# A change to a kernel

A Trainium2 kernel in raw Bass. Each change is traced through the code before it is run; then its result is given, and at the end why.

## The inputs

From the reference program:

~~~python
D_MODEL = 1024
BATCH = 1
SEQ = 256
DEPTH = 1
CHUNK = 64
EPS = 1e-6
GLA_HEADS = 4
GLA_DK = 128
GLA_DV = 128
GLA_LOWRANK = 16
GLA_TAU = 16.0
GLA_QK = GLA_HEADS * GLA_DK
GLA_V = GLA_HEADS * GLA_DV
SGU_GROUPS = 4
SGU_GROUP_DIM = 128
SGU_BLOCK = 128
SGU_W = SGU_GROUPS * SGU_GROUP_DIM
PEER_HEADS = 8
PEER_DKEY = 256
PEER_NKEYS = 128
PEER_TOPK = 16
PEER_EXPERTS = PEER_NKEYS * PEER_NKEYS
PEER_TOKEN_BLOCK = 128
IN_COLS = (GLA_QK, GLA_QK, GLA_V, GLA_V, GLA_LOWRANK, SGU_W, SGU_W, D_MODEL, D_MODEL)
IN_WIDTH = sum(IN_COLS)
ATTN_HEADS = 8
ATTN_QK_DIM = 32
ATTN_V_DIM = 2 * ATTN_QK_DIM
ATTN_WIDTH = ATTN_HEADS * ATTN_V_DIM
Q_BLOCK = 128
SSM_HEADS = 16
SSM_HEAD_DIM = 64
SSM_WIDTH = SSM_HEADS * SSM_HEAD_DIM
SSM_GROUPS = 2
SSM_HEADS_PER_GROUP = SSM_HEADS // SSM_GROUPS
SSM_STATE = 128
CONV_WIDTH = 4
CHUNK_2 = 128
MIX_WIDTH = ATTN_WIDTH + SSM_WIDTH
D_FF = 2816
Q_COLS = ATTN_HEADS * 2 * ATTN_QK_DIM
K_COLS = ATTN_HEADS * 2 * ATTN_QK_DIM
def setup_inputs(seed=0):
    out = dict(first_inputs(seed))
    for name, value in second_inputs(seed + 1).items():
        if name != "x":
            out[name + "_2"] = value
    return out
def setup_inputs(seed=0):
    import zlib
    import numpy as np
    out = dict(_drawn_inputs(seed))
    spreads = {}
    factors = {'gla_norm_g': 7.925,
     'sgu_ln_g': 11.824,
     'sgu_ln_b': 11.82,
     'sgu_b': 8.311,
     'lambda_q1_2': 8.0,
     'lambda_k1_2': 6.248,
     'lambda_k2_2': 45.925,
     'attn_subln_g_2': 3.068,
     'conv_b_2': 3.429,
     'ffn2_post_g_2': 3.571,
     'norm2_g': 2.829}
    for name, (base, spread) in spreads.items():
        noise = np.random.default_rng([zlib.crc32(name.encode()), seed]).standard_normal(out[name].shape)
        drawn = base * np.exp(spread * noise) if base else spread * noise
        out[name] = __import__('jax').numpy.asarray(drawn.astype(out[name].dtype))
    for name, factor in factors.items():
        out[name] = (out[name] * factor).astype(out[name].dtype)
    return out
~~~

## The kernel

This version passes the check below. Parts that the changes do not touch are left out, as marked.

~~~python
import math
from contextlib import ExitStack
import concourse.bass as bass
from concourse import mybir
P = 128
T, D = 256, 1024
NT, NK = T // P, D // P
RING = 3
PART = 1024
ITEM = 2 * PART
NBUF = 3
EPS = 1e-6
GLA_H, GLA_TAU, CH = 4, 16.0, 64
# ... lines 14 to 24 left out
XC = 12
CONVW = 4
NORM_PARTS = [2, 2, 2, 2, 4, 2, 4, 2, 4]
# ... lines 28 to 37 left out
S_WA, S_WB, S_WO, S_WQ, S_EXP = (4 * n for n in (10, 11, 12, 14, 18))
FIRST, BESIDE = 34, 32
EARLY = FIRST + BESIDE
# ... lines 41 to 45 left out
S_FFA = S_EXP + 2 * P
S_MIX = S_FFA + 3 * NF
S_XB, S_AQ, S_AK, S_AV, S_ZZ = (S_MIX + 4 * n for n in (0, 3, 4, 5, 6))
S_WM = S_MIX + 32
S_FFB = S_WM + 8
S_END = S_FFB + 3 * NF
COLS = {}
# ... lines 53 to 55 left out
    COLS[_name] = (_at, _n)
    _at += _n
NCOLS = _at
# ... lines 59 to 69 left out
def _use(*names_who):
    for name, who in names_who:
        USE_PART[name] = _parts - 1
        MAIN.append((name, who))
# ... lines 74 to 99 left out
BY_HALF = (0, 2, 1, 3)
# ... lines 101 to 105 left out
for _h in range(8):
    _part(), _part(main=f"wq{_h}"), _use((f"wq{_h}", "act"))
    if _h:
        _use((f"sc{_h - 1}", "act"))
_use(("sc7", "act"))
assert _parts == S_EXP
for _n in range(EARLY):
    _part(other=("h_done", _n + 1))
for _n in range(EARLY):
    _part(other=("a_used", _n + 1))
assert _parts == S_LATE and BESIDE % FOUR == 0 and EARLY % UN == 0 and (P - 2 - EARLY) % UN == 0
_part(other=("h_done", EARLY + 1)), _part(other=("h_done", EARLY + 2))
# ... lines 118 to 124 stand in the diff
        _part(), _part(other=("gu_done", base + f + 2)), _part(other=("fa_used", (NF - 1) * (base > 0) + f + 1))
    _part(main=last + "3")
    _use(*[(f"{last}{i}", "dve") for i in range(4)])
assert _parts == S_FFA
FFA_COUNT = _counted
_feed_forward(0, "fa")
_use(("dt", "dve"))
for _j in range(3):
    _by_feature(f"xb{2 * _j}", f"xb{2 * _j + 1}", "act", "act")
_use(("cum", "act"), *[(f"ss{i}", "act") for i in range(4)])
_by_feature("aq0", "aq1", "dve", "dve")
_use(("cb", "dve"), *[(f"ss{i}", "act") for i in range(4, 8)])
_by_feature("ak0", "ak1", "dve", "dve")
_use(*[(f"at{i}", "dve") for i in range(16)])
# ... lines 139 to 171 left out
STREAMS = {"n1": (0, "norm1"), "ya": (0, "gla"), "yb": (4, None), "mg": (0, None), "n2": (0, "norm2"),
# ... lines 173 to 180 left out
    return sum(1 for _, e in MAIN[:i + 1] if e == who)
def program(nc, x, panels1, experts, ffa, panels2, ffb, cols, conv_cols, w_low, w_gate_up, w_sgu, k12, w_dt,
# ... lines 183 to 191 left out
    with ctx:
        def sb(name, shape, dt=f32):
            return ctx.enter_context(nc.sbuf_tensor(name, shape, dt))
        def sem(name):
            return ctx.enter_context(nc.semaphore(name))
# ... lines 197 to 200 left out
        X = sb("X", [P, NT, D])
# ... lines 202 to 206 left out
        ident = sb("ident", [P, P])
        iota = HAl[:, 0, 0:P]
        C = sb("C", [P, NCOLS])
        small = sb("small", [P, 24])
        nst = small[:, 0:20].rearrange("p (a n) -> p a n", a=2)
        warm = small[:, 20:24]
        ps = ctx.enter_context(nc.psum_tensor("ps", [P, 8, 512], f32))
# ... lines 214 to 218 left out
        class Cut:
            def __init__(self, at=0):
                self.at = at
            def __call__(self, *dims):
                n = math.prod(dims)
                v = arena[:, self.at:self.at + n]
                self.at += n
                assert self.at <= P * T - 64, self.at
                if len(dims) == 2:
                    v = v.rearrange("p (a b) -> p a b", a=dims[0])
                if len(dims) == 3:
                    v = v.rearrange("p (a b c) -> p a b c", a=dims[0], b=dims[1])
                return v
# ... lines 232 to 234 left out
        cut = Cut()
        XN = cut(NT, D)
        Kk, V, R, SU, SV = (cut(NT, 512) for _ in range(5))
        GA, GB = cut(NT, D), cut(NT, D)
# ... lines 239 to 243 left out
        cut = Cut(QP_AT)
        QP = cut(16, T)
        cut = Cut(CONST_AT)
        MDEC, WG, ALR = cut(P), cut(512), cut(T)
        C2 = cut(2)
        KS = cut(2, P)
# ... lines 250 to 255 stand in the diff
        WB1 = cut(NBUF * PART // 2).bitcast(bf16).rearrange("p (b n) -> p b n", b=NBUF)
        IOTA = cut(P)
        cut = Cut(EARLY * T)
# ... lines 259 to 266 left out
        cut = Cut(EARLY * T)
# ... lines 268 to 275 left out
        cut = Cut()
        XN2 = cut(NT, D)
        XRAW = cut(XC, T + CONVW - 1)
        XBC = cut(XC, T)
        Z = cut(NT, D)
# ... lines 281 to 285 left out
        YOFF = cut(D)
# ... lines 287 to 296 left out
        AMAX, ASUM = cut(16, 2), cut(16, 2)
        PG = cut(D)
# ... lines 299 to 303 left out
        AT = Cut(2048)(24, P)
        at_aout = 2048 + XC * (T + CONVW - 1) + XC * T + 2048 + 2048 + 1024 + 4096 + 6144
        TA = [TA0, Cut(at_aout)(SSM_H, P)]
        W = [XN2.rearrange("p a b -> p (a b)").rearrange("p (h s) -> p h s", h=SSM_H), TA0]
        XDS = Cut(2048)(D)
        ASQ = prf[:, 3072:4096].rearrange("p (t n) -> p t n", t=NT)
# ... lines 310 to 315 stand in the diff
        slot_ready = [sem(f"slot_ready{s}") for s in range(RING)]
        part_hi, part_lo, part_used = sem("part_hi"), sem("part_lo"), sem("part_used")
        raw_used, xt_hi, xt_lo, xt_b = sem("raw_used"), sem("xt_hi"), sem("xt_lo"), sem("xt_b")
        x_in = [sem(f"x_in{tt}") for tt in range(NT)]
        cols_in, low_in, consts_in, rows_in = sem("cols_in"), sem("low_in"), sem("consts_in"), sem("rows_in")
        final_in, post_in, mix_in, out_done = sem("final_in"), sem("post_in"), sem("mix_in"), sem("out_done")
        pool_const, pool_const2 = sem("pool_const"), sem("pool_const2")
        dve_step, act_step, dve_hidden = sem("dve_step"), sem("act_step"), sem("dve_hidden")
        main_done = sem("main_done")
        main_read = {"act": sem("main_read_act"), "dve": sem("main_read_dve")}
# ... lines 326 to 332 stand in the diff
        ya_ready, vn_ready, yb_ready, merged, masked = (sem("ya_ready"), sem("vn_ready"), sem("yb_ready"),
                                                        sem("merged"), sem("masked"))
        top_shift, top_exp, sel_ready = sem("top_shift"), sem("top_exp"), sem("sel_ready")
        hot_ready, one_ready, one_scaled = sem("hot_ready"), sem("one_ready"), sem("one_scaled")
        beside_ones, beside_done = sem("beside_ones"), sem("beside_done")
        gate_mm, gate_out, gate_mul = sem("gate_mm"), sem("gate_out"), sem("gate_mul")
        h_sum, gate_sum = sem("h_sum"), sem("gate_sum")
        h_done, gelu_done, a_ready, a_used = sem("h_done"), sem("gelu_done"), sem("a_ready"), sem("a_used")
        small_split = sem("small_split")
        gu_done, silu_done, fa_ready, fa_used = sem("gu_done"), sem("silu_done"), sem("fa_ready"), sem("fa_used")
        dt_abs, dt_ln, ad_ready = sem("dt_abs"), sem("dt_ln"), sem("ad_ready")
        xraw_in, conv_out, conv_silu = sem("xraw_in"), sem("conv_out"), sem("conv_silu")
        lam_sum, lam_exp = sem("lam_sum"), sem("lam_exp")
        att_max, att_exp, att_a, att_y = sem("att_max"), sem("att_exp"), sem("att_a"), sem("att_y")
        ta_ready, xd_ready, xskip_ready, xds_ready = (sem("ta_ready"), sem("xd_ready"), sem("xskip_ready"),
                                                      sem("xds_ready"))
        w_ready, ssm_gated, ssm_sq, ssm_y = sem("w_ready"), sem("ssm_gated"), sem("ssm_sq"), sem("ssm_y")
        def bank(name):
            return ps[:, MAIN_AT[name] % 4]
# ... lines 352 to 356 left out
        def read_out(eng, name):
            i = MAIN_AT[name]
            who = MAIN[i][1]
            eng.wait_ge(main_read[who], reads_upto(i, who))
# ... lines 361 to 420 left out
        block = ctx.enter_context(nc.Block())
        @block.sync
# ... lines 423 to 429 stand in the diff
                    sp.wait_ge(raw_used, item - RAW2 + 1)
                else:
                    p = 2 * (item if item < RAW2 else item - 2) + 1
                    sp.wait_ge(part_lo, p + 1)
            def load(item, src):
                before = before_in(ITEM_SLOT, item)
                if before is not None:
                    wait_item_used(before)
                sp.dma_start(raw[:, ITEM_SLOT[item], :], src).then_inc(slot_ready[ITEM_SLOT[item]], 16)
            for j in range(EXP0):
                load(j, panels1[j])
            def stream(item0, count, src, split0):
                for j in range(RING):
                    if item0 == I_PRE and ITEM_SLOT[item0 + j] == SPARE_SLOT:
                        sp.wait_ge(gate_mm, T // ONES)
                    load(item0 + j, src[j])
                turns = (count - RING) // RING
                with sp.Fori(0, turns, 1) as i:
                    for s in range(RING):
                        sp.wait_ge(part_lo, i * (2 * RING) + (split0 + 2 * s + 2))
                        slot = ITEM_SLOT[item0 + s]
                        sp.dma_start(raw[:, slot, :], src[i * RING + (RING + s)]).then_inc(slot_ready[slot], 16)
# ... lines 452 to 457 left out
            with sp.Fori(0, BESIDE // 4 - 1, 1) as i:
                for s in range(2):
                    slot = ITEM_SLOT[I_G + s]
                    sp.wait_ge(part_lo, i * 4 + (S_G + 2 * s + 2))
                    sp.dma_start(raw[:, slot, :], beside[i * 2 + (2 + s)]).then_inc(slot_ready[slot], 16)
            stream(I_PRE, P - EARLY // 2, experts[EARLY // 2:], S_PRE)
            sp.dma_start(FG, row_post[0:1, :].broadcast_to([P, D])).then_inc(final_in, 16)
# ... lines 465 to 468 left out
            for tt, (done, n) in enumerate(((x_half, 4), (x_new, 6))):
                sp.wait_ge(done, n)
                sp.dma_start(out[0, P * tt:P * tt + P, :], X[:, tt, :]).then_inc(out_done, 16)
            sp.wait_ge(out_done, 16 * NT)
        @block.gpsimd
        def _(pool):
            pool.iota(IOTA, pattern=[[1, P]], base=0, channel_multiplier=0,
                      allow_small_or_imprecise_dtypes=True).then_inc(pool_const, 1)
            pool.memset(ident[:, :], 0.0).then_inc(pool_const, 1)
# ... lines 478 to 493 left out
            for g in range(4):
                pool.affine_select(out=WS[:, g, 0:CH], in_=WS[:, g, 0:CH], compare_op=ALU.is_ge, fill=0.0,
                                   base=CH - 1, pattern=[[0, CH]], channel_multiplier=-1).then_inc(masked, 1)
            pool.wait_ge(merged, 4)
            pool.memset(G[:, FIRST:EARLY, :], 1.0).then_inc(beside_ones, 1)
# ... lines 499 to 501 left out
            pool.wait_ge(x_new, 2)
# ... lines 503 to 525 left out
            for c in range(2):
                xs = XS[:, c, :].rearrange("p (h n) -> p h n", h=SSM_H)
                pool.tensor_tensor(XD[:, c, :].rearrange("p (h n) -> p h n", h=SSM_H), xs,
                                   DT[:, c, :].unsqueeze(2).broadcast_to([P, SSM_H, SSM_P]), ALU.mult)\
                    .then_inc(xd_ready, 1)
            pool.wait_ge(xd_ready, 2)
            for c in range(2):
                xs = XS[:, c, :].rearrange("p (h n) -> p h n", h=SSM_H)
                pool.tensor_tensor(xs, xs, SMALL[:, 2, :].unsqueeze(2).broadcast_to([P, SSM_H, SSM_P]), ALU.mult)\
                    .then_inc(xskip_ready, 1)
            read_out(pool, "cum")
            pool.tensor_tensor(XDS.rearrange("p (h n) -> p h n", h=SSM_H),
                               XD[:, 0, :].rearrange("p (h n) -> p h n", h=SSM_H),
                               ECUM[:, 2, :].unsqueeze(2).broadcast_to([P, SSM_H, SSM_P]), ALU.mult)\
# ... lines 540 to 546 stand in the diff
                        pe.wait_ge(*waits(j))
                    four = list(enumerate(srcs[4 * j:4 * j + 4]))
# ... lines 549 to 554 stand in the diff
                return [src[:, tt, P * k:P * k + P] for k in range(n) for tt in range(NT)]
            def products(out, stationary, moving, w_moving, start, stop):
                (xh, xl, x3), (wh, wl) = (stationary, moving) if w_moving else (moving, stationary)
# ... lines 558 to 590 left out
            def v_part(outs, p, acts, start, stop, order=range(4)):
                last = []
                for i in order:
                    tt, hf = i // 2, i % 2
                    t, c = slice(P * tt, P * tt + P), slice(512 * hf, 512 * hf + 512)
                    last.append(products(outs[i], tuple(a[:, t] for a in acts),
                                         (whi[:, buf(p), c], wlo[:, buf(p), c]), True, start, stop))
                return last
            def hidden_acts(b):
                return HAh[:, b], HAl[:, b], HAh[:, b]
# ... lines 601 to 673 left out
            for tt in range(NT):
                claim(pe, f"d{tt}")
                pe.matmul(bank(f"d{tt}"), MDEC, L[:, tt, :], start=True, stop=True).then_inc(main_done, 1)
# ... lines 677 to 728 left out
            transposes("mg", tiles(XN, NK), waits=lambda j: (merged, 2 + j // 2 * 2))
# ... lines 730 to 797 left out
            exps = [bank(f"ex{i}") for i in range(4)]
            def expert(n, u, b):
                pe.wait_ge(part_lo, n * 2 + (S_EXP + 3))
                pe.wait_ge(h_sum, n + (1 - EARLY))
                hidden_wide(u, b)
                output(n, u + 1, n * 2 + (S_EXP + 4), b)
# ... lines 804 to 810 stand in the diff
                else:
                    last[-1].then_inc(a_used, 1)
            for i in range(4):
                claim(pe, f"ex{i}")
            for n in range(UN):
                output(n, S_PRE + n, S_PRE + n + 1, n % 2, start=(n == 0))
            with pe.Fori(1, EARLY // UN, 1) as i:
# ... lines 818 to 822 left out
            with pe.Fori(0, (P - 2 - EARLY) // UN, 1) as i:
                for s in range(UN):
                    expert(i * UN + (EARLY + s), S_LATE + 2 + 2 * s, s % 2)
            output(P - 2, S_EXP + 2 * P - 2, S_EXP + 2 * P - 1, 0)
            output(P - 1, S_EXP + 2 * P - 1, S_EXP + 2 * P, 1, stop=True)
            def feed_forward(s0, base, outs):
# ... lines 829 to 836 left out
                def down(f, p, lo, b, start=False, stop=False):
                    pe.wait_ge(part_lo, lo)
                    pe.wait_ge(fa_ready, f + (fb + 1))
                    last = v_part([bank(name) for name in outs], p, hidden_acts(b), start, stop)
# ... lines 841 to 843 left out
                    else:
                        last[-1].then_inc(fa_used, 1)
# ... lines 846 to 851 stand in the diff
                for f in range(2):
                    chunk(f, f, start=(f == 0))
                with pe.Fori(1, (NF - 2) // 2, 1) as i:
                    for s in range(2):
# ... lines 856 to 865 stand in the diff
            for k in range(NK):
                chunk_in(k)
                c = slice(SSM_H * k, SSM_H * k + P)
                last = products(bank("dt")[:, 0:T], (HAh[:, 0, c], HAl[:, 0, c]),
                                (XTh[:, k], XTl[:, k], XTh[:, k]), False, k == 0, k == NK - 1)
            last.then_inc(main_done, 1)
            by_feature(["xb0"], S_XB)
            read_out(pe, "dt")
            t_claim(pe, "dtt", 0)
            for tt in range(NT):
                last = pe.transpose(t_bank("dtt", 0)[:, SSM_H * tt:SSM_H * tt + SSM_H],
                                    DTT[0:SSM_H, P * tt:P * tt + P], ident[0:SSM_H, 0:SSM_H])
# ... lines 878 to 880 left out
            transposes("xs", [XBC[:, k, P * tt:P * tt + P] for k in range(8) for tt in range(NT)],
                       waits=lambda j: (conv_silu, j + 1))
# ... lines 883 to 937 left out
            transposes("pt", [PR[:, h // 2, 2 * (h % 2), P * j:P * j + P] for h in range(AT_H) for j in range(3)],
                       waits=lambda j: (att_a, (4 * j + 3) // 6 + 1))
# ... lines 940 to 945 left out
            read_out(pe, "av1")
            for tt in range(NT):
                claim(pe, f"ao{tt}")
                for h in range(AT_H):
                    for j in range(tt + 1):
                        last = pe.matmul(bank(f"ao{tt}")[:, AT_V * h:AT_V * h + AT_V], AT[:, 3 * h + tt + j, :],
# ... lines 952 to 954 left out
            transposes("att", tiles(AOUT, 4))
            t_read_all(pe, "att", 2)
            names = [f"wm{i}" for i in range(4)]
            raw_panel(names, [RAW2, RAW2 + 1], [MIXA[:, k] for k in range(4)])
            pe.wait_ge(ssm_y, 1)
# ... lines 960 to 966 stand in the diff
        def _(act):
            steps = [0]
            parts = [0]
            def split_to(p):
                for q in range(parts[0], p + 1):
                    round_part(act, q)
                parts[0] = max(parts[0], p + 1)
# ... lines 974 to 977 left out
            def take(name):
                split_to(limit(USE_PART[name]))
                act.wait_ge(main_done, MAIN_AT[name] + 1)
                return bank(name)
            def after(name):
                split_to(limit(USE_PART[name]))
                read_out(act, name)
# ... lines 985 to 987 left out
            def link(ins):
                steps[0] += 1
                ins.then_inc(act_step, 1)
                act.wait_ge(act_step, steps[0])
# ... lines 992 to 1003 stand in the diff
                act.activation(warm[:, i:i + 1], ident[:, 0:1], ACT.Sqrt)
            def head_root(i, n):
                act.wait_ge(head_ms, i + 1)
                act.activation(hst[:, i % 2, 1, 0:n], hst[:, i % 2, 0, 0:n], ACT.Sqrt).then_inc(head_sd, 1)
            def turned(stage, pairs, dst, gain=None):
                for j in t_mine(1, stage, pairs):
                    turned_pair(stage, j)
                    for q in range(2):
                        k = 2 * j + q
                        last = act.activation(dst[:, k, :], t_bank(stage, j)[:, T * q:T * q + T], ACT.Copy,
                                              scale=1.0 if gain is None else gain(k))
                    last.then_inc(t_read[1], 1)
            def stream_hi(stage):
                c0, gain = STREAMS[stage]
                for j in range(dict(TSTAGES)[stage]):
                    turned_pair(stage, j)
                    for q in range(2):
                        k = 2 * j + q
                        last = act.activation(XTh[:, c0 + k, :], t_bank(stage, j)[:, T * q:T * q + T], ACT.Copy,
                                              scale=col(gain, k) if gain else 1.0)
                    last.then_inc(xt_hi, 1)
            act.dma_start(WG[0:LOWR + 1, :], w_gate_up).then_inc(consts_in, 16)
            act.dma_start(KS, k12).then_inc(consts_in, 16)
            act.dma_start(LNG, row_ln[0:1, :].broadcast_to([P, 512])).then_inc(rows_in, 16)
            act.dma_start(LNB, row_ln[1:2, :].broadcast_to([P, 512])).then_inc(rows_in, 16)
            act.dma_start(WS, w_sgu).then_inc(rows_in, 16)
# ... lines 1030 to 1036 stand in the diff
            link(act.activation(ZA, ZA, ACT.Exp, scale=-1.0))
            act.activation(ZA, ZA, ACT.Ln, bias=1.0).then_inc(gla_ln, 1)
            act.wait_ge(gla_l, 1)
# ... lines 1040 to 1063 left out
            tiles = [X[:, tt, :] for tt in range(NT)]
# ... lines 1065 to 1103 left out
            def gate_copy(g, b):
                act.wait_ge(gate_mm, g + 1)
                src = ps[:, 4 + 2 * b:6 + 2 * b, :].rearrange("p k (j c) -> p c (k j)", j=4)
                act.activation(G[:, EARLY:, bass.ds(g * ONES, ONES)], src[:, EARLY:], ACT.Copy).then_inc(gate_out, 1)
# ... lines 1108 to 1129 left out
            def expert_gelu(n, b):
                act.wait_ge(h_sum, n + (1 - EARLY))
                act.activation(HID[:, b, :], HID[:, b, :], ACT.Gelu_apprx_tanh).then_inc(gelu_done, 1)
# ... lines 1133 to 1143 left out
            with act.Fori(1, (P - 2 - EARLY) // UN, 1) as i:
                for s in range(UN):
                    n, p = i * UN + (EARLY + s), S_LATE + 2 + 2 * s
# ... lines 1147 to 1152 left out
            parts[0] = S_EXP + 2 * P - 2
            split_to(S_EXP + 2 * P - 2)
            expert_gelu(P - 2, 0)
            split_to(S_EXP + 2 * P - 1)
# ... lines 1157 to 1164 stand in the diff
            act.dma_start(SMALL, row_small.rearrange("(o a) n -> o a n", o=1).broadcast_to([P, 3, SSM_H]))\
# ... lines 1166 to 1172 stand in the diff
                    act.activation(HID[:, b, :], HID[:, b, :], ACT.Silu).then_inc(silu_done, 1)
                used = NF - 1 if base else 0
                counted = FFB_COUNT if base else FFA_COUNT
# ... lines 1176 to 1179 left out
                with act.Fori(1, NF // 2 - 1, 1) as i:
                    for s in range(2):
                        f, p = i * 2 + s, s0 + 2 + 3 * s
                        for j in range(3):
# ... lines 1184 to 1187 left out
                            elif j == 1:
                                act.wait_ge(gu_done, f + (base + 1))
# ... lines 1190 to 1206 left out
            norm_stats(5, tiles, [lambda: act.wait_ge(x_half, 2), lambda: act.wait_ge(x_new, 4)])
            act.dma_start(PG, row_post[2:3, :].broadcast_to([P, D])).then_inc(post_in, 16)
# ... lines 1209 to 1281 left out
            for tt in range(NT):
                act.wait_ge(ssm_gated, tt + 1)
                for g in range(2):
                    c = slice(512 * g, 512 * g + 512)
                    last = act.activation(SSQ[:, tt, c], XS[:, tt, c], ACT.Square,
                                          accum_out=hst[:, 3 % 2, 0, 2 * tt + g:2 * tt + g + 1])
            last.then_inc(ssm_sq, 1)
            head_root(2, 16)
            turned("att", 2, MIXA, lambda k: col("subln"))
# ... lines 1291 to 1299 stand in the diff
        @block.vector
        def _(dve):
            steps = [0]
            parts = [0]
            def split_to(p):
                for q in range(parts[0], p + 1):
                    if not pooled(q):
                        rest_part(dve, q)
                parts[0] = max(parts[0], p + 1)
# ... lines 1309 to 1322 left out
            def link(ins):
                steps[0] += 1
                ins.then_inc(dve_step, 1)
                dve.wait_ge(dve_step, steps[0])
            def read_done(ins):
                ins.then_inc(main_read["dve"], 1)
            def norm_mean(i, parts):
                dve.wait_ge(norm_sq, sum(NORM_PARTS[:i + 1]))
                src = nst[:, i % 2, 0:2]
                if parts == 4:
                    s = nst[:, i % 2, 0:4].rearrange("p (t h) -> p t h", t=2)
                    src = nst[:, i % 2, 4:6]
                    link(dve.tensor_tensor(src, s[:, :, 0], s[:, :, 1], ALU.add))
                dve.tensor_scalar(nst[:, i % 2, 4:6], src, 1.0 / D, EPS, ALU.mult, ALU.add).then_inc(norm_ms, 1)
            def norm_root(i, gain=1.0):
                dve.wait_ge(norm_sd, i + 1)
                link(dve.reciprocal(nst[:, i % 2, 8:10], nst[:, i % 2, 6:8]))
                if gain != 1.0:
                    link(dve.tensor_scalar(nst[:, i % 2, 8:10], nst[:, i % 2, 8:10], gain, None, ALU.mult))
            def pre_norm(i, dst):
                norm_mean(i, 2)
                norm_root(i)
# ... lines 1345 to 1362 stand in the diff
            def head_scale(i, n, width, gain=1.0):
                dve.tensor_scalar(hst[:, i % 2, 0, 0:n], hst[:, i % 2, 0, 0:n], 1.0 / width, EPS, ALU.mult, ALU.add)\
                   .then_inc(head_ms, 1)
                dve.wait_ge(head_sd, i + 1)
                link(dve.reciprocal(hst[:, i % 2, 1, 0:n], hst[:, i % 2, 1, 0:n]))
                if gain != 1.0:
                    link(dve.tensor_scalar(hst[:, i % 2, 1, 0:n], hst[:, i % 2, 1, 0:n], gain, None, ALU.mult))
                return hst[:, i % 2, 1, 0:n]
            def turned(stage, pairs, dst, gain=None):
# ... lines 1372 to 1381 left out
            def stream_lo(stage):
                c0, gain = STREAMS[stage]
                for j in range(dict(TSTAGES)[stage]):
                    turned_pair(stage, j)
                    dve.wait_ge(xt_hi, STREAM_AT[stage] + j + 1)
                    for q in range(2):
                        k = 2 * j + q
                        last = dve.scalar_tensor_tensor(XTl[:, c0 + k, :], t_bank(stage, j)[:, T * q:T * q + T],
                                                        col(gain, k) if gain else 1.0,
                                                        XTh[:, c0 + k, :].bitcast(f32), ALU.mult, ALU.subtract)
                    last.then_inc(xt_lo, 1)
                    if stage in B_STREAMS:
                        k = c0 + 2 * j
                        dve.tensor_copy(XB1[:, k:k + 2, :], XTh[:, k:k + 2, :].bitcast(f32)).then_inc(xt_b, 1)
            def small_parts(src, n):
                w = src.rearrange("p k c -> p (k c)").unsqueeze(1).broadcast_to([P, n, P])
                hi, lo = (part[:, 0, 0:P * n].rearrange("p (a c) -> p a c", a=n) for part in (HAh, HAl))
                link(dve.tensor_copy(hi, w))
                dve.tensor_tensor(lo, w, hi.bitcast(f32), ALU.subtract).then_inc(small_split, 1)
            for tt in range(NT):
                dve.wait_ge(x_in[tt], 16)
# ... lines 1403 to 1409 stand in the diff
            read_done(dve.tensor_copy(ALR[0:LOWR, :], b[0:LOWR, 0:T]))
            for j in range(2):
# ... lines 1412 to 1414 left out
            for tt in range(NT):
                b = take(f"z{tt}")
                link(dve.tensor_scalar(L[:, tt, :], b, 0.0, None, ALU.min))
                read_done(dve.scalar_tensor_tensor(ZA[:, tt, :], L[:, tt, :], -2.0, b, ALU.mult, ALU.add))
            after("z1")
            dve.sem_inc(gla_abs, 1)
# ... lines 1421 to 1443 left out
            dve.sem_inc(gla_state, 1)
# ... lines 1445 to 1465 left out
            dve.tensor_tensor(SV, SV, LNB.unsqueeze(1).broadcast_to([P, NT, 512]), ALU.add).then_inc(vn_ready, 1)
# ... lines 1467 to 1482 left out
            dve.sem_inc(yb_ready, 1)
            stream_lo("ya")
            for name, gate in (("pa", GA), ("pb", GB)):
                for i in range(4) if name == "pa" else BY_HALF:
                    tt, hf = i // 2, i % 2
# ... lines 1488 to 1492 left out
                    if name == "pb" and tt == 1:
                        after(f"pb{i}")
                        for t in range(NT):
                            c = slice(512 * hf, 512 * hf + 512)
                            dve.tensor_tensor(XN[:, t, c], GA[:, t, c], GB[:, t, c], ALU.add).then_inc(merged, 1)
# ... lines 1498 to 1500 left out
            for i in range(4):
                hf, tt = i // 2, i % 2
# ... lines 1503 to 1506 left out
            dve.sem_inc(x_new, 1)
# ... lines 1508 to 1576 left out
            dve.sem_inc(t_read[0], 1)
# ... lines 1578 to 1628 left out
            def early_hidden(n, b, wait_used=True):
                if wait_used:
                    dve.wait_ge(a_used, n - 1)
                dve.tensor_copy(HAh[:, b, :], G[:, n, :]).then_inc(dve_hidden, 1)
                dve.wait_ge(dve_hidden, n + 1)
# ... lines 1634 to 1649 left out
            def expert_gate(n, b):
                dve.wait_ge(gelu_done, n + 1)
                dve.wait_ge(a_ready, n)
                dve.tensor_tensor(HAf, HID[:, b, :], G[:, n, :], ALU.mult).then_inc(dve_hidden, 1)
                dve.wait_ge(dve_hidden, n * 2 + (1 - EARLY))
                dve.wait_ge(a_used, n - 1)
                dve.tensor_copy(HAh[:, b, :], HAf).then_inc(dve_hidden, 1)
                dve.wait_ge(dve_hidden, n * 2 + (2 - EARLY))
                dve.tensor_tensor(HAl[:, b, :], HAf, HAh[:, b, :].bitcast(f32), ALU.subtract).then_inc(a_ready, 1)
# ... lines 1659 to 1664 left out
            with dve.Fori(1, (P - 2 - EARLY) // UN, 1) as i:
                for s in range(UN):
                    n, p = i * UN + (EARLY + s), S_LATE + 2 + 2 * s
# ... lines 1668 to 1674 left out
            parts[0] = S_EXP + 2 * P - 2
            split_to(S_EXP + 2 * P - 2)
            hidden_sum(P - 1, 1)
            expert_gate(P - 2, 0)
# ... lines 1679 to 1720 stand in the diff
                times_up(0, 0, wait_used=False)
                split_to(s0 + 5)
# ... lines 1723 to 1736 left out
                parts[0] = s0 + 3 * NF - 4
# ... lines 1738 to 1740 left out
                gate_add(NF - 1, 1)
                split_to(s0 + 3 * NF - 1)
# ... lines 1743 to 1754 stand in the diff
            pre_norm(5, XN2)
            stream_lo("mix")
# ... lines 1757 to 1760 left out
            link(dve.tensor_tensor(DT, t_bank("dtt", 0)[:, 0:2 * SSM_H].rearrange("p (t h) -> p t h", t=NT),
                                   SMALL[:, 0, :].unsqueeze(1).broadcast_to([P, NT, SSM_H]), ALU.add))
            dve.sem_inc(t_read[T_AT["dtt"] % 2], 1)
# ... lines 1764 to 1767 left out
            dve.tensor_reduce(LS[:, 0:2], lam[:, :, 0, :], AX, ALU.add).then_inc(lam_sum, 1)
# ... lines 1769 to 1821 left out
            def normalise(r):
# ... lines 1823 to 1825 left out
                second = ASUM[:, four, :].rearrange("p (h b) t -> p h b t", b=2)[:, :, 1, :]
# ... lines 1827 to 1844 left out
            for i in range(4):
# ... lines 1846 to 1849 left out
                if i == 1:
                    after("yd1")
                    after("zz3")
                    dve.tensor_tensor(XS[:, 0, :], XS[:, 0, :], Z[:, 0, :], ALU.mult).then_inc(ssm_gated, 1)
# ... lines 1854 to 1863 left out
            link(dve.tensor_tensor(XS[:, 1, :], XS[:, 1, :], YOFF, ALU.add))
            dve.tensor_tensor(XS[:, 1, :], XS[:, 1, :], Z[:, 1, :], ALU.mult).then_inc(ssm_gated, 1)
# ... lines 1866 to 1870 left out
            link(dve.tensor_reduce(hst[:, 2 % 2, 0, 0:16], ASQ.rearrange("p t (h v) -> p (t h) v", h=AT_H), AX, ALU.add))
            rs = head_scale(2, 16, AT_V, 1.0 - LAMBDA_INIT)
            a16 = AOUT.rearrange("p t (h v) -> p (t h) v", h=AT_H)
            dve.tensor_tensor(a16, a16, rs.unsqueeze(2).broadcast_to([P, 16, AT_V]), ALU.mult).then_inc(att_y, 1)
            turned("att", 2, MIXA, lambda k: col("subln"))
            dve.wait_ge(ssm_sq, 1)
            rs = head_scale(3, 4, 512)
# ... lines 1878 to 1888 stand in the diff
    import numpy as np
    import concourse.bacc as bacc
    from concourse.bass_utils import run_bass_kernel_spmd as run
    a = {k: np.asarray(v) for k, v in inputs.items()}
    def items(parts):
        return parts.reshape(-1, 2, P, PART).transpose(0, 2, 1, 3).reshape(-1, P, ITEM)
    def tok(w):
        return items(w.reshape(4, 2, P, 512).transpose(0, 2, 1, 3).reshape(4, P, PART))
    def feat(w):
        return items(w.reshape(NK, P, 4, P).transpose(2, 1, 0, 3).reshape(4, P, PART))
    def wide(w):
        return items(w.reshape(4, P, D))
    def features(v, n):
        return v.reshape(n, P).T
# ... lines 1903 to 1910 left out
    v = a["peer_v"][0].reshape(P, P, D).transpose(1, 0, 2)
    between = np.stack([u[EARLY + 2:], v[EARLY:-2]], axis=1).reshape(-1, P, PART)
    experts = items(np.concatenate([u[:EARLY], v[:EARLY], u[EARLY:EARLY + 2], between, v[-2:]]))
    def ffn(n):
        gu = np.stack([a[f"ffn{n}_w_{w}_2"][0].reshape(NK, P, NF, P).transpose(2, 1, 0, 3).reshape(NF, P, PART)
                       for w in ("gate", "up")], axis=1)
        down = a[f"ffn{n}_w_down_2"][0].reshape(NF, 1, P, D)
        steps = np.concatenate([gu[1:], down[:-1]], axis=1).reshape(-1, P, PART)
# ... lines 1919 to 1922 left out
    p2 += [wide(a["w_out_2"][0][512 * j:512 * j + 512]) for j in range(3)]
    cols = np.concatenate([
# ... lines 1925 to 1931 stand in the diff
        "x": a["x"], "panels1": np.concatenate(p1), "experts": experts, "ffa": ffn(1), "panels2": np.concatenate(p2),
        "ffb": ffn(2), "cols": cols, "conv_cols": conv_cols,
        "w_low": w_in[:, 2048:2064].reshape(NK, P, LOWR).transpose(1, 0, 2),
        "w_gate_up": np.concatenate([a["w_gate_up"][0], a["b_gate"]]),
        "w_sgu": a["sgu_w"][0].transpose(2, 0, 1),
        "k12": np.stack([a["peer_k1"][0].T, a["peer_k2"][0].T], axis=1),
        "w_dt": w2[:, 4096:4112].reshape(NK, P, SSM_H).transpose(1, 0, 2),
        "row_ln": np.concatenate([a["sgu_ln_g"], a["sgu_ln_b"]]),
        "row_post": np.stack([a["final_g"], a["ffn1_post_g_2"][0], a["mix_post_g_2"][0], a["ffn2_post_g_2"][0]]),
# ... lines 1941 to 1951 left out
~~~

## The check

Each version is built for the chip and then run in the instruction-level simulator with its race detector on. The run must end, and the outputs must be finite and agree with the reference within bounds. A version can fail by a data race, a semaphore race, a deadlock, NaN or inf, wrong values, a read of memory that it has not written, or a refusal by the build. The simulator fills memory that was never written with NaN and refuses most reads of bytes that still belong to an earlier tile. The race detector takes semaphore waits and drains, with what follows from them, as order. Queue order serves between TensorE's matmuls and transposes, except in the row-tile case below; on another engine it does not order a compute instruction's write after an earlier compute instruction's read, whatever the distance. It also counts as data races, when nothing orders them, two engines on one PSUM bank and 32-partition quadrant, reads included; two matmuls from different row tiles of one tiling mode into one bank and quadrant; and two Pool instructions in which different Q7 cores both read or both write the same 16 partitions, the cores being counted from each operand's start partition. A wait on an engine's compute instruction covers its earlier compute instructions. Most reads of SBUF or PSUM bytes last written under another tensor's name are refused, padding included.

## Change 1, to the kernel above

~~~diff
--- before.py
+++ after.py
@@ -118,7 +118,7 @@
 for _n in range(EARLY, P - 2):
     _part(other=("h_done", _n + 3)), _part(other=("a_used", _n + 1))
 _part(other=("a_used", P - 1)), _part(main="ex3")
-_use(*[(f"ex{i}", "dve") for i in range(4)])
+_use(*[(f"ex{i}", "dve") for i in BY_HALF])
 def _feed_forward(base, last):
     _part(), _part(other=("gu_done", base + 1))
     for f in range(NF - 1):
@@ -250,6 +250,7 @@
         WL = cut(NK, LOWR)
         DEC = cut(16)
         BNS, MV = cut(NT, 6), cut(NT, 2)
+        FINAL = cut(8)
         assert cut.at <= TAIL_AT
         cut = Cut(TAIL_AT)
         XB1 = cut(NK * T // 2).bitcast(bf16).rearrange("p (k t) -> p k t", k=NK)
@@ -310,6 +311,8 @@
         SSQ = Z
         MIXA = AQ
         HID, HAf = sel[:, 0:2], sel[:, 2]
+        RSB = YOFF[:, 0:T]
+        SQUARES = [Z, Cut(at_aout - 13312)(NT, D)]
         FG = XBC.rearrange("p c t -> p (c t)")[:, 0:D]
         ONE1 = [t[:, SPARE_BUF].rearrange("p (j c) -> p j c", j=ONES) for t in (whi, wlo)]
         ONE2 = raw[:, SPARE_SLOT].rearrange("p (b j c) -> p b j c", b=2, j=ONES)
@@ -326,7 +329,8 @@
         t_done = sem("t_done")
         t_read = [sem("t_read_0"), sem("t_read_1")]
         norm_sq, norm_ms, norm_sd, norm_out = sem("norm_sq"), sem("norm_ms"), sem("norm_sd"), sem("norm_out")
-        x_new, x_half = sem("x_new"), sem("x_half")
+        x_new, x_half, x_piece = sem("x_new"), sem("x_half"), sem("x_piece")
+        yf_ready, rs_ready, rs_spread = sem("yf_ready"), sem("rs_ready"), sem("rs_spread")
         gla_abs, gla_ln, gla_l, gla_e = sem("gla_abs"), sem("gla_ln"), sem("gla_l"), sem("gla_e")
         gla_kd, gla_state = sem("gla_kd"), sem("gla_state")
         head_ms, head_sd = sem("head_ms"), sem("head_sd")
@@ -423,7 +427,8 @@
         def _(sp):
             for tt in range(NT):
                 sp.dma_start(X[:, tt, :], x[0, P * tt:P * tt + P, :]).then_inc(x_in[tt], 16)
-            sp.dma_start(C[:, :], cols).then_inc(cols_in, 16)
+            sp.dma_start(C[:, :], cols[:, 0:NCOLS]).then_inc(cols_in, 16)
+            sp.dma_start(FINAL, cols[:, NCOLS:NCOLS + 8]).then_inc(cols_in, 16)
             sp.dma_start(WL, w_low).then_inc(low_in, 16)
             def wait_item_used(item):
                 if item in (RAW2, RAW2 + 1):
@@ -540,7 +545,7 @@
                 .then_inc(xds_ready, 1)
         @block.tensor
         def _(pe):
-            def transposes(stage, srcs, norm=None, waits=None):
+            def transposes(stage, srcs, norm=None, waits=None, pieces=None):
                 for j in range((len(srcs) + 3) // 4):
                     t_claim(pe, stage, j)
                     if waits is not None:
@@ -549,6 +554,8 @@
                     for n, (q, s) in enumerate(four[0::2] + four[1::2]):
                         if norm is not None and j == 0 and n in (0, 2):
                             pe.wait_ge(norm_out, 2 * norm + n // 2 + 1)
+                        if pieces is not None and j % 2 == 0 and n in (0, 2):
+                            pieces(j + n // 2)
                         last = pe.transpose(t_bank(stage, j)[:, P * q:P * q + P], s, ident[:, :])
                     last.then_inc(t_done, 1)
             def tiles(src, n):
@@ -804,7 +811,7 @@
             def output(n, p, lo, b, start=False, stop=False):
                 pe.wait_ge(part_lo, lo)
                 pe.wait_ge(a_ready, n + 1)
-                last = v_part(exps, p, hidden_acts(b), start, stop)
+                last = v_part(exps, p, hidden_acts(b), start, stop, BY_HALF)
                 if stop:
                     for ins in last:
                         ins.then_inc(main_done, 1)
@@ -846,6 +853,11 @@
                 for name in outs:
                     claim(pe, name)
                 gate_up(0, s0, s0 + 1, 0, wait_bank=base > 0)
+                pe.wait_ge(rs_ready, 2 if base else 1)
+                for tt in range(NT):
+                    last = pe.matmul(bank(outs[3])[:, P * tt:P * tt + P], nst[:, 1, 8 + tt:9 + tt].broadcast_to([P, P]),
+                                     ident[:, :], start=True, stop=True)
+                last.then_inc(rs_spread, 1)
                 def chunk(f, s, start=False):
                     gate_up(f + 1, s0 + 2 + 3 * s, f * 3 + (s0 + 3), (s + 1) % 2, wait_bank=not start)
                     down(f, s0 + 4 + 3 * s, f * 3 + (s0 + 5), s % 2, start=start)
@@ -856,10 +868,10 @@
                         chunk(i * 2 + s, s)
                 chunk(NF - 2, 0)
                 down(NF - 1, s0 + 3 * NF - 1, s0 + 3 * NF, 1, stop=True)
-            transposes("ffa", tiles(XN2, NK), norm=2)
+            transposes("ffa", tiles(X, NK), pieces=lambda n: read_out(pe, f"ex{BY_HALF[n]}"))
             new_stream("ffa")
             feed_forward(S_FFA, 0, [f"fa{i}" for i in range(4)])
-            transposes("mix", tiles(XN2, NK), norm=3)
+            transposes("mix", tiles(XN2, NK), norm=2)
             new_stream("mix")
             pe.wait_ge(small_split, 2)
             claim(pe, "dt")
@@ -960,7 +972,7 @@
             transposes("ssm", tiles(XS, NK))
             new_stream("ssm")
             wide_panel(names, S_WM, range(NK), start=False)
-            transposes("ffb", tiles(XN2, NK), norm=4)
+            transposes("ffb", tiles(X, NK), pieces=lambda n: pe.wait_ge(x_piece, n + 1))
             new_stream("ffb")
             feed_forward(S_FFB, NF, [f"fb{i}" for i in range(4)])
         @block.scalar
@@ -992,12 +1004,17 @@
             def read_done(ins):
                 ins.then_inc(main_read["act"], 1)
             def norm_stats(i, parts, arrive=None):
+                norm_squares(i, parts, arrive)
+                norm_roots(i)
+            def norm_squares(i, parts, arrive=None):
+                squares = (XN if i < 2 else SQUARES[i % 2]).rearrange("p t d -> p (t d)")
                 for n, part in enumerate(parts):
                     if arrive:
                         arrive[n]()
                     w = part.shape[-1]
-                    act.activation(XN.rearrange("p t d -> p (t d)")[:, w * n:w * n + w], part, ACT.Square,
+                    act.activation(squares[:, w * n:w * n + w], part, ACT.Square,
                                    accum_out=nst[:, i % 2, n:n + 1]).then_inc(norm_sq, 1)
+            def norm_roots(i):
                 act.wait_ge(norm_ms, i + 1)
                 act.activation(nst[:, i % 2, 6:8], nst[:, i % 2, 4:6], ACT.Sqrt).then_inc(norm_sd, 1)
             def warm_root(i):
@@ -1030,7 +1047,7 @@
             act.wait_ge(pool_const, 6)
             warm_root(0)
             norm_stats(0, [X[:, tt, :] for tt in range(NT)], [lambda tt=tt: act.wait_ge(x_in[tt], 16) for tt in range(NT)])
-            act.wait_ge(cols_in, 16)
+            act.wait_ge(cols_in, 16 * 2)
             stream_hi("n1")
             split_to(6)
             act.wait_ge(gla_abs, 1)
@@ -1157,8 +1174,12 @@
             expert_gelu(P - 1, 1)
             split_to(S_FFA + 1)
             warm_root(1)
-            norm_stats(2, tiles, [lambda: read_out(act, "ex1"), lambda: read_out(act, "ex3")])
-            norm_stats(3, tiles, [lambda: act.wait_ge(x_half, 1), lambda: act.wait_ge(x_new, 3)])
+            stream_hi("ffa")
+            split_to(S_FFA + 2)
+            norm_squares(2, tiles, [lambda: read_out(act, "ex1"), lambda: read_out(act, "ex3")])
+            norm_squares(3, [XN2[:, tt, :] for tt in range(NT)], [lambda: act.wait_ge(yf_ready, 1), lambda: act.wait_ge(yf_ready, 2)])
+            norm_roots(2)
+            norm_roots(3)
             act.dma_start(PG, row_post[1:2, :].broadcast_to([P, D])).then_inc(post_in, 16)
             act.dma_start(WD, w_dt).then_inc(mix_in, 16)
             act.dma_start(CONV, conv_cols).then_inc(mix_in, 16)
@@ -1166,7 +1187,6 @@
                .then_inc(mix_in, 16)
             act.dma_start(LAM, row_lam.rearrange("(o a) n -> o a n", o=1).broadcast_to([P, 4, AT_D]))\
                .then_inc(mix_in, 16)
-            stream_hi("ffa")
             def feed_forward(s0, base):
                 def silu(f, b):
                     act.wait_ge(gate_sum, f + (base + 1))
@@ -1291,9 +1311,10 @@
             head_root(3, 4)
             stream_hi("ssm")
             norm_stats(6, *products_of("wm"))
-            norm_stats(7, tiles, [lambda: act.wait_ge(x_half, 3), lambda: act.wait_ge(x_new, 5)])
             act.dma_start(PG, row_post[3:4, :].broadcast_to([P, D])).then_inc(post_in, 16)
             stream_hi("ffb")
+            split_to(S_FFB + 2)
+            norm_stats(7, tiles, [lambda: act.wait_ge(x_half, 3), lambda: act.wait_ge(x_new, 5)])
             feed_forward(S_FFB, NF)
             warm_root(3)
             norm_stats(8, *products_of("fb"))
@@ -1345,18 +1366,27 @@
                 for tt in range(NT):
                     last = dve.tensor_scalar(dst[:, tt, :], X[:, tt, :], nst[:, i % 2, 8 + tt:9 + tt], None, ALU.mult)
                     last.then_inc(norm_out, 1)
-            def post_norm(i, names, gain, loads):
+            def post_norm(i, names, gain, loads, pieces=False):
                 dve.wait_ge(post_in, 16 * loads)
                 for n, name in enumerate(names):
                     tt, hf = n // 2, n % 2
                     take(name)
-                    dve.wait_ge(norm_sq, sum(NORM_PARTS[:i]) + n + 1)
                     if n == len(names) - 1:
                         norm_mean(i, 4)
                     read_done(dve.tensor_tensor(XN2[:, tt, 512 * hf:512 * hf + 512], bank(name),
                                                 PG[:, 512 * hf:512 * hf + 512], ALU.mult))
                 norm_root(i, gain)
                 dve.wait_ge(main_read["dve"], reads_upto(MAIN_AT[names[-1]], "dve"))
+                if pieces:
+                    for hf in range(2):
+                        c = slice(512 * hf, 512 * hf + 512)
+                        for tt in range(NT):
+                            dve.scalar_tensor_tensor(X[:, tt, c], XN2[:, tt, c], nst[:, i % 2, 8 + tt:9 + tt],
+                                                     X[:, tt, c], ALU.mult, ALU.add).then_inc(x_piece, 1)
+                    dve.wait_ge(x_piece, 4)
+                    dve.sem_inc(x_half, 1)
+                    dve.sem_inc(x_new, 1)
+                    return
                 for tt, done in enumerate((x_half, x_new)):
                     dve.scalar_tensor_tensor(X[:, tt, :], XN2[:, tt, :], nst[:, i % 2, 8 + tt:9 + tt], X[:, tt, :],
                                              ALU.mult, ALU.add).then_inc(done, 1)
@@ -1403,7 +1433,9 @@
             dve.wait_ge(low_in, 16)
             small_parts(WL, 2)
             pre_norm(0, XN)
-            dve.wait_ge(cols_in, 16)
+            dve.wait_ge(cols_in, 16 * 2)
+            ffa = C[:, COLS["ffa"][0]:COLS["ffa"][0] + 8]
+            link(dve.tensor_tensor(ffa, ffa, FINAL, ALU.mult))
             stream_lo("n1")
             dve.wait_ge(pool_const, 5)
             b = take("alr")
@@ -1679,42 +1711,59 @@
             split_to(S_EXP + 2 * P - 1)
             expert_gate(P - 1, 1)
             split_to(S_FFA + 1)
-            for i in range(4):
+            for i in BY_HALF:
                 tt, hf = i // 2, i % 2
                 b = take(f"ex{i}")
                 xp = X[:, tt, 512 * hf:512 * hf + 512]
                 read_done(dve.tensor_tensor(xp, xp, b, ALU.add))
             after("ex3")
             dve.sem_inc(x_new, 1)
+            stream_lo("ffa")
+            split_to(S_FFA + 2)
+            dve.wait_ge(final_in, 16)
+            for tt in range(NT):
+                dve.tensor_tensor(XN2[:, tt, :], X[:, tt, :], FG, ALU.mult).then_inc(yf_ready, 1)
             norm_mean(2, 2)
             norm_root(2)
-            dve.wait_ge(final_in, 16)
+            mean, first, second = nst[:, 1, 4:6], nst[:, 0, 8:10], nst[:, 1, 8:10]
+            link(dve.tensor_tensor(mean, first, first, ALU.mult))
+            dve.wait_ge(norm_sq, sum(NORM_PARTS[:4]))
+            link(dve.tensor_tensor(mean, mean, nst[:, 1, 0:2], ALU.mult))
+            dve.tensor_scalar(mean, mean, 1.0 / D, EPS, ALU.mult, ALU.add).then_inc(norm_ms, 1)
+            norm_root(3)
+            dve.tensor_tensor(second, second, first, ALU.mult).then_inc(rs_ready, 1)
             for tt, done in enumerate((x_half, x_new)):
-                dve.scalar_tensor_tensor(X[:, tt, :], X[:, tt, :], nst[:, 2 % 2, 8 + tt:9 + tt], FG, ALU.mult,
-                                         ALU.mult).then_inc(done, 1)
-            dve.wait_ge(x_half, 1)
-            dve.wait_ge(x_new, 3)
+                dve.tensor_scalar(X[:, tt, :], XN2[:, tt, :], nst[:, 0, 8 + tt:9 + tt], None, ALU.mult)\
+                   .then_inc(done, 1)
             def feed_forward(s0, base):
                 used = NF - 1 if base else 0
+                def hidden_step(f, n):
+                    dve.wait_ge(dve_hidden, f * 5 + (2 * P + 5 * base - EARLY + n))
                 def gate_add(f, b):
                     dve.wait_ge(gu_done, f + (base + 1))
                     dve.tensor_reduce(HID[:, b, :], ps[:, 4 + 2 * b].rearrange("p (a t) -> p t a", a=2), AX, ALU.add)\
-                       .then_inc(gate_sum, 1)
+                       .then_inc(dve_hidden, 1)
+                    hidden_step(f, 1)
+                    dve.tensor_tensor(HID[:, b, :], HID[:, b, :], RSB, ALU.mult).then_inc(gate_sum, 1)
                 def times_up(f, b, wait_used=True):
                     if wait_used or f or base:
                         dve.wait_ge(fa_ready, f + base)
                     dve.tensor_reduce(HAf, ps[:, 5 + 2 * b].rearrange("p (a t) -> p t a", a=2), AX, ALU.add)\
                        .then_inc(dve_hidden, 1)
-                    dve.wait_ge(dve_hidden, f * 3 + (2 * P + 3 * base - EARLY + 1))
+                    hidden_step(f, 2)
+                    dve.tensor_tensor(HAf, HAf, RSB, ALU.mult).then_inc(dve_hidden, 1)
+                    hidden_step(f, 3)
                     dve.wait_ge(silu_done, f + (base + 1))
                     dve.tensor_tensor(HAf, HID[:, b, :], HAf, ALU.mult).then_inc(dve_hidden, 1)
-                    dve.wait_ge(dve_hidden, f * 3 + (2 * P + 3 * base - EARLY + 2))
+                    hidden_step(f, 4)
                     if wait_used:
                         dve.wait_ge(fa_used, f + (used - 1))
                     dve.tensor_copy(HAh[:, b, :], HAf).then_inc(dve_hidden, 1)
-                    dve.wait_ge(dve_hidden, f * 3 + (2 * P + 3 * base - EARLY + 3))
+                    hidden_step(f, 5)
                     dve.tensor_tensor(HAl[:, b, :], HAf, HAh[:, b, :].bitcast(f32), ALU.subtract)\
                        .then_inc(fa_ready, 1)
+                dve.wait_ge(rs_spread, 2 if base else 1)
+                link(dve.tensor_copy(RSB, bank("fb3" if base else "fa3")[:, 0:T]))
                 split_to(s0 + 2)
                 gate_add(0, 0)
                 split_to(s0 + 4)
@@ -1743,12 +1792,12 @@
                 times_up(NF - 1, 1)
                 if not base:
                     split_to(S_MIX + 1)
-            pre_norm(3, XN2)
-            stream_lo("ffa")
             feed_forward(S_FFA, 0)
             dve.wait_ge(mix_in, 16 * 4)
             dve.wait_ge(fa_used, NF - 1)
             small_parts(WD, 2)
+            dve.wait_ge(x_half, 1)
+            dve.wait_ge(x_new, 3)
             post_norm(4, [f"fa{i}" for i in range(4)], 0.5, 1)
             dve.wait_ge(x_half, 2)
             dve.wait_ge(x_new, 4)
@@ -1878,11 +1927,12 @@
             y4 = XS.rearrange("p t (g n) -> p (t g) n", g=2)
             dve.tensor_tensor(y4, y4, rs.unsqueeze(2).broadcast_to([P, 4, 512]), ALU.mult).then_inc(ssm_y, 1)
             stream_lo("ssm")
-            post_norm(6, [f"wm{i}" for i in range(4)], 1.0, 2)
-            dve.wait_ge(x_half, 3)
-            dve.wait_ge(x_new, 5)
-            pre_norm(7, XN2)
+            post_norm(6, [f"wm{i}" for i in range(4)], 1.0, 2, pieces=True)
             stream_lo("ffb")
+            split_to(S_FFB + 2)
+            norm_mean(7, 2)
+            norm_root(7)
+            dve.sem_inc(rs_ready, 1)
             feed_forward(S_FFB, NF)
             post_norm(8, [f"fb{i}" for i in range(4)], 0.5, 3)
 def kernel(**inputs):
@@ -1925,7 +1975,7 @@
         features(a["norm1_g"][0], 8), features(a["norm2_g"][0], 8), features(a["gla_norm_g"][0], 4),
         features(a["ffn1_pre_g_2"][0], 8), features(a["mix_pre_g_2"][0], 8), features(a["ffn2_pre_g_2"][0], 8),
         np.tile(a["attn_subln_g_2"][0], 2)[:, None], features(a["ssm_norm_g_2"][0], 8),
-        a["sgu_b"][0].T], axis=1)
+        a["sgu_b"][0].T, features(a["final_g"], 8)], axis=1)
     conv_cols = np.concatenate([a["conv_w_2"][0].reshape(CONVW, XC, P).transpose(2, 1, 0),
                                 a["conv_b_2"][0].reshape(XC, P).T[:, :, None]], axis=2)
     arrays = {
~~~

### Trace

1. The hunks in order.
 - `_use` for ex0..ex3 takes BY_HALF = (0,2,1,3), so MAIN order, banks and waits of ex* change.
 - FINAL, 8 columns, is cut in the arena.
 - RSB is laid over YOFF; SQUARES = Z and an arena piece at at_aout − 13312.
 - Semaphores x_piece, yf_ready, rs_ready, rs_spread are added.
 - The cols load splits into two DMAs, and cols_in is waited to 32.
 - `transposes` gains `pieces`; "ffa" and "ffb" transpose X itself, "mix" waits norm 2.
 - The expert output runs in BY_HALF order.
 - PE spreads the row scale through bank(outs[3]).
 - `norm_stats` splits into squares and roots, with squares going to SQUARES for i ≥ 2.
 - ACT reorders stream_hi("ffa"), norms 2, 3 and 7.
 - DVE `post_norm` loses its per-name norm_sq wait and gains `pieces`.
 - The ffa columns are multiplied by FINAL; the feed-forward multiplies by RSB and has five dve_hidden steps per f.
 - The host appends final_g to cols.

2. BY_HALF order. MAIN becomes ex0, ex2, ex1, ex3. `v_part(..., BY_HALF)` returns its last instructions in the same order, and each does `then_inc(main_done, 1)`, so `take` of MAIN_AT + 1 matches. DVE reads in the order 0,2,1,3, so `read_out` counts match too. For norm 2, ACT waits for ex1 (three reads: ex0, ex2, ex1, all of tt 0) and then ex3. This agrees.

3. `pieces` in `transposes`. The sources run k outer, tt inner. Group j holds k = 2j, 2j+1; the reordered four is tt0, tt0, tt1, tt1. At j = 0, n = 0 and 2 give pieces 0 and 1: ex0 (tt0, hf0) and ex2 (tt1, hf0). At j = 2 they are pieces 2 and 3: ex1 and ex3. Columns 0..511 are k 0..3, that is j 0 and 1. The ffb order, `for hf` over `for tt`, gives the same four. Closed by those loops.

4. Space of SQUARES. at_aout = 2048 + 3108 + 3072 + 2048 + 2048 + 1024 + 4096 + 6144 = 23588; minus 13312 is 10276. XN2 ends at 2048, XRAW at 5156, XBC at 8228, Z at 10276. So SQUARES[1] is the 2048 columns following Z. Neither piece meets XN2, nor FG in XBC. The names that sit there are left out. Before ffa these were early rows of G, last read long before `read_out(act, "ex1")`.

5. Does X get overwritten while still read? `dve.tensor_scalar(X..., XN2...)` follows stream_lo("ffa"), whose `turned_pair` covers the PE transposes, and norm_mean(2), which waits norm_sq 6 for ACT's reads. DVE's own yf writes of XN2 are covered through norm_sq 8, since ACT's norm 3 squares wait yf_ready 2. Ordered.

6. Statistics of norms 2 and 3. ACT issues squares 2, squares 3, root 2, root 3. DVE issues the yf products before norm_mean(2), so squares 3 can run. norm_ms goes to 3, ACT root 2, norm_sd 3; mean = first² · sum; norm_ms 4, norm_sd 4. No cycle. The product first·second is the scale that X·final_g·pre_g needs, and the FINAL product of the ffa columns supplies the rest.

7. The spread. `nst[:, 1, 8+tt:9+tt].broadcast_to([P, P])` against ident gives out[m, n] = r[n] in all partitions. PE waits rs_ready. DVE copies the bank to RSB after rs_spread, with `link`. The next PE write to that bank is `down(0)`, which waits fa_ready, raised after the copy. The start flag's clear, as the Trainium skill's PSUM page gives it, touches only bits, so the first tt half's data stays. At base 1, YOFF's earlier reader is a linked DVE add. Closed.

8. dve_hidden counts. Per f: gate 1, up 2, scaled 3, product 4, copy 5. DVE issues gate_add(f+1) in left-out lines, so the interleaving against `f * 5 + n` cannot be checked fully from the print. This stays open.

9. `post_norm`: the removed line was `dve.wait_ge(norm_sq, sum(NORM_PARTS[:i]) + n + 1)`. Which order did it carry? ACT's `norm_stats(i, *products_of("wm"))` squares the product banks, with `part` the bank's half, and increments norm_sq once per part; four parts for i = 4, 6, 8. DVE reads the same `bank(name)` in the multiply by PG. The old squares went to XN, which shares its start with XN2, so the wait also kept the squares off XN2. Moving squares to Z removes that SBUF reason only.

10. Is there still an order between the two reads of one bank? Take i = 4, n = 0, bank(fa0). DVE: `take("fa0")` waits main_done, then `tensor_tensor(XN2..., bank(name), PG...)`. ACT: its arrival for the first part is in left-out lines, which the diff leaves untouched. Before the change DVE's read of fa0 waited for norm_sq 8 + 1 = 9, raised by ACT's read. ACT's arrival therefore could not have waited for DVE's read without deadlock. No ACT → DVE edge remains at n = 0: DVE has only `post_in`, from a DMA issued by ACT before feed_forward, and main_done, from PE.

11. n = 1 and n = 2 are the same. At n = 3, `norm_mean(i, 4)` comes first and waits norm_sq 12, so fa3 alone is still ordered. The waits for x_half 1 and x_new 3 ahead of post_norm(4) are DVE's own increments and order nothing against ACT.

12. Is a read with a read a fault? The Trainium skill's PSUM page says that ScalarE and VectorE on one bank and quadrant collide, reads against reads included, and that colliding reads return wrong data. The check counts this as a data race. Both engines cover all 128 partitions of the bank.

13. The rest. In `pieces`, X writes wait main_read for XN2, x_piece 4 precedes the two sem_incs, and x_half and x_new still end at 4 and 6. norm 7 waits x_half 3 and x_new 5, norm_sq 20. S_FFA+2 and S_FFB+2 reuse buffers of parts whose last users (ex3, wm3) are done. cols_in 32 takes both DMAs in full. No earlier failure shows.

14. Weighing: the open points (dve_hidden interleave, names in the hidden cuts) show no contradiction. The unordered ACT and DVE reads of banks fa0 to fa2 stand on every schedule in which order is counted by semaphores, and are first met at post_norm(4). The forecast is a data race on a PSUM bank.

Verdict before the run: it fails with a data race (chance of passing: 5 in 100).

### Result

The version failed with a data race.

~~~text
PsumBankConflict: PSUM bank conflict (core 0): DVE READ(ps) and the earlier Activation READ(ps) both use PSUM bank 0, partitions 0-31, and nothing orders them: the earlier instruction is Activation instruction #875 and engine DVE is only synchronized with Activation instructions through #873.
Prior Instruction I-6554 : ACT Activation wait:S[main_done]>=69 out=[dt.float32@arena_set+8228:[[32768, 128], [1, 512]], dt.float32@small_set:[[24, 128], [1, 1]]] in=[dt.float32@ps_set:[[4096, 128], [1, 512]], 0, 1, 0] func=ActivationFunctionType.Square  update:S[norm_sq]++1
Current Instruction I-8800 : DVE TensorTensor wait:S[main_done]>=69 out=[dt.float32@arena_set:[[32768, 128], [1, 512]]] in=[dt.float32@ps_set:[[4096, 128], [1, 512]], dt.float32@arena_set+27564:[[32768, 128], [1, 512]]] op=AluOpType.mult  update:S[main_read_dve]++1
~~~

## Trying a fix

Steps 9 to 12 found it: Activation #875 squares PSUM bank 0, DVE I-8800 reads it, ordered only through #873. The removed per-name `norm_sq` wait must return. Separately, the `row_post[3:4, :]` load follows `norm_ms` 7, raised before DVE's last PG read; it needs `x_new` 5.

~~~diff
--- before.py
+++ after.py
@@ -1312,8 +1312,8 @@
             stream_hi("ssm")
             norm_stats(6, *products_of("wm"))
-            act.dma_start(PG, row_post[3:4, :].broadcast_to([P, D])).then_inc(post_in, 16)
             stream_hi("ffb")
             split_to(S_FFB + 2)
             norm_stats(7, tiles, [lambda: act.wait_ge(x_half, 3), lambda: act.wait_ge(x_new, 5)])
+            act.dma_start(PG, row_post[3:4, :].broadcast_to([P, D])).then_inc(post_in, 16)
             feed_forward(S_FFB, NF)
             warm_root(3)
@@ -1372,4 +1372,5 @@
                     tt, hf = n // 2, n % 2
                     take(name)
+                    dve.wait_ge(norm_sq, sum(NORM_PARTS[:i]) + n + 1)
                     if n == len(names) - 1:
                         norm_mean(i, 4)
~~~

DVE now reads each product bank after the Activation square of it: counts 9 to 12, 15 to 18 and 21 to 24, matching `NORM_PARTS`. The PG load follows `x_new` 5, hence every PG read of norm 6, and `post_norm(8)` needs it only later, so no cycle arises. The waits add no increments. The remaining risk is a further fault in the second half, which the first run never reached, most likely in left-out lines. Chance of passing: 84 in 100.

The patched version passed the check.

The run confirms that both edits together pass; none ran on a chip, no message reports the `PG` race, which is read from the printed lines, and no run tested the `PG` edit alone. The patch cures the bank fault and keeps the rest of the change. It gives up the early `PG` load and the freedom of DVE to read a bank before ACT. "it needs `x_new` 5" is too strong: `read_out(act, "wm3")` before the load would order it too. That the `norm_sq` wait "must return" is also too strong: for the first three banks, making ACT's square wait for DVE's read would keep the two reads apart as well.

## Why change 1 failed

The deciding rule is in the check and the Trainium skill's PSUM page: two engines on one bank and quadrant conflict, reads against reads included. Before the change the wait on `norm_sq` in `post_norm` protected these lines. A run on the chip could go wrong too: that page gives `PSUM_COLLISION` and wrong data when the two reads overlap.

The `PG` load falls under another rule: a DMA may overwrite a buffer that another engine's compute instructions read only after a wait that covers its last reader. Before the change norm 7's waits stood between `norm_stats(6, ...)` and the load.

The trace in hindsight. The forecast was right. Steps 9 to 11 decided it. One detail of step 9 is false as written: `part` is not the bank's half but the whole bank, 512 columns as the message prints, which is half of a row of D; no conclusion rests on it. The message confirms step 4's 8228 and step 10's missing edge.

Step 13 listed the remaining places but passed over the `PG` load moved ahead of norm 7, an unordered write against DVE's last `PG` read; the patched version moves it back.

Steps 8 and 10 rested on left-out lines, step 10 bridging its gap by a deadlock argument; step 13's buffer reuse was also unseen. The patched version keeps the `dve_hidden` counts and the arena cuts, which settles those doubts for the checker.

To carry over. When a wait is dropped, for instance because an SBUF buffer moved, check whether it also kept two engines' accesses to one PSUM bank and quadrant apart, reads included; when a DMA load moves earlier, check that the waits it leaves behind did not cover the last reader of its destination.
